# A change to a kernel

A Trainium2 kernel in Tile. Each change is traced through the code before it is run; then its result is given, and at the end why.

## The inputs

From the reference program:

~~~python
D_MODEL = 1024
BATCH = 1
SEQ = 256
DEPTH = 2
GRID_W = 64
CTX_LEN = 256
HEAD_DIM = 128
FNET_GROUPS = 4
FNET_GROUP_DIM = 64
FNET_WIDTH = FNET_GROUPS * FNET_GROUP_DIM
GQA_Q_HEADS = 6
GQA_KV_HEADS = 2
GQA_GROUP = GQA_Q_HEADS // GQA_KV_HEADS
AB_IN_WIDTH = FNET_WIDTH + (GQA_Q_HEADS + 2 * GQA_KV_HEADS) * HEAD_DIM
AB_OUT_WIDTH = FNET_WIDTH + GQA_Q_HEADS * HEAD_DIM
ROPE_THETA = 10000.0
Q_BLOCK = 128
NA_HEADS = 8
NA_WIDTH = NA_HEADS * HEAD_DIM
NA_KH = 8
NA_KW = 16
NA_ROWS_PER_BLOCK = Q_BLOCK // GRID_W
NEG_INF = -1e30
N_EXPERTS = 64
TOP_K = 8
EXPERT_DIM = 256
SHARED_DIM = 256
ROUTE_SCALE = 2.5
MOE_BLOCK = 128
DN_ALPHA = (2 * DEPTH) ** 0.25
DN_BETA = (8 * DEPTH) ** -0.25
N_EVEN = (DEPTH + 1) // 2
N_ODD = DEPTH // 2
LN_EPS = 1e-6
RMS_EPS = 1e-6
kernel_name = "hybrid_fourier_gqa_natten_moe_deepnorm"
_drawn_inputs = setup_inputs
def setup_inputs(seed: int = 0) -> dict:
    key = jax.random.key(seed)
    ks = iter(jax.random.split(key, 32))
    D = D_MODEL
    def nrm(shape, scale):
        return jax.random.normal(next(ks), shape, jnp.float32) * scale
    return {
        "x": nrm((BATCH, SEQ, D), 1.0),
        "c": nrm((BATCH, D), 1.0),
        "ctx": nrm((BATCH, CTX_LEN, D), 1.0),
        "c_ctx": nrm((D,), 1.0),
        "w_mod": nrm((DEPTH, D, 6 * D), 0.5 * D ** -0.5),
        "b_mod": nrm((DEPTH, 6 * D), 0.02),
        "ln1_g": 1.0 + nrm((DEPTH, D), 0.05),
        "ln1_b": nrm((DEPTH, D), 0.02),
        "ln2_g": 1.0 + nrm((DEPTH, D), 0.05),
        "ln2_b": nrm((DEPTH, D), 0.02),
        "ab_w_in": nrm((N_EVEN, D, AB_IN_WIDTH), D ** -0.5),
        "ab_w_fnet": nrm((N_EVEN, FNET_GROUPS, FNET_GROUP_DIM, FNET_GROUP_DIM), FNET_GROUP_DIM ** -0.5),
        "ab_q_norm": 1.0 + nrm((N_EVEN, HEAD_DIM), 0.05),
        "ab_k_norm": 1.0 + nrm((N_EVEN, HEAD_DIM), 0.05),
        "ab_w_out": nrm((N_EVEN, AB_OUT_WIDTH, D), AB_OUT_WIDTH ** -0.5 * DN_BETA),
        "na_w_in": nrm((N_ODD, D, 3 * NA_WIDTH), D ** -0.5),
        "na_rpb": nrm((N_ODD, NA_HEADS, 2 * NA_KH - 1, 2 * NA_KW - 1), 0.5),
        "na_w_out": nrm((N_ODD, NA_WIDTH, D), NA_WIDTH ** -0.5 * DN_BETA),
        "moe_w_router": nrm((DEPTH, D, N_EXPERTS), D ** -0.5),
        "moe_bias": nrm((DEPTH, N_EXPERTS), 0.01),
        "moe_w_gate": nrm((DEPTH, N_EXPERTS, D, EXPERT_DIM), D ** -0.5),
        "moe_w_up": nrm((DEPTH, N_EXPERTS, D, EXPERT_DIM), D ** -0.5),
        "moe_w_down": nrm((DEPTH, N_EXPERTS, EXPERT_DIM, D), EXPERT_DIM ** -0.5 * DN_BETA),
        "sh_w_gate": nrm((DEPTH, D, SHARED_DIM), D ** -0.5),
        "sh_w_up": nrm((DEPTH, D, SHARED_DIM), D ** -0.5),
        "sh_w_down": nrm((DEPTH, SHARED_DIM, D), SHARED_DIM ** -0.5 * DN_BETA),
    }
def setup_inputs(seed=0):
    import zlib
    import numpy as np
    out = dict(_drawn_inputs(seed))
    spreads = {}
    factors = {'ctx': 3.64, 'ab_q_norm': 8.0, 'ab_k_norm': 8.0, 'na_rpb': 8.0}
    for name, (base, spread) in spreads.items():
        noise = np.random.default_rng([zlib.crc32(name.encode()), seed]).standard_normal(out[name].shape)
        drawn = base * np.exp(spread * noise) if base else spread * noise
        out[name] = __import__('jax').numpy.asarray(drawn.astype(out[name].dtype))
    for name, factor in factors.items():
        out[name] = (out[name] * factor).astype(out[name].dtype)
    return out
~~~

## The kernel

This version passes the check below.

~~~python
import math
from contextlib import ExitStack
import numpy as np
import concourse.bass as bass
import concourse.tile as tile
from concourse import mybir
from concourse.bass import ds
from concourse._compat import with_exitstack
F32 = mybir.dt.float32
F32R = mybir.dt.float32r
BF = mybir.dt.bfloat16
I32 = mybir.dt.int32
AF = mybir.ActivationFunctionType
OP = mybir.AluOpType
AX = mybir.AxisListType
PSUM = bass.MemoryType.PSUM
DRAM = bass.MemoryType.DRAM
D = 1024
NTOK = 256
HD = 128
NE = 64
NJ = 8
FF = 256
ALPHA = 4.0 ** 0.25
EPS = 1e-6
SCALE = HD ** -0.5
RSCALE = 2.5
FAR = 4096.0
MAXB = 96
NK4 = 13
GRP = 2
SG = 8
PLAN = [(3, 33, 14), (3, 5, 28)]
def _jobs(ns, nb, npair):
    big = [(r,) for r in range(ns + nb)]
    pair = [(ns + nb + 2 * k, ns + nb + 2 * k + 1) for k in range(npair)]
    out, big = big[:ns], big[ns:]
    nb, done = len(big), 0
    n = nb + npair
    for i in range(n):
        if big and (not pair or done * n <= i * nb):
            out.append(big.pop(0))
            done += 1
        else:
            out.append(pair.pop(0))
    return out
JOBS = [_jobs(*p) for p in PLAN]
@with_exitstack
def tile_block(ctx: ExitStack, tc: tile.TileContext, I, out):
    nc = tc.nc
    V, A, G, T, S = nc.vector, nc.scalar, nc.gpsimd, nc.tensor, nc.sync
    const = ctx.enter_context(tc.tile_pool(name="const", bufs=1))
    wp = ctx.enter_context(tc.tile_pool(name="wp", bufs=1))
    keep = ctx.enter_context(tc.tile_pool(name="keep", bufs=1))
    pp = ctx.enter_context(tc.tile_pool(name="pp", bufs=8, space=PSUM))
    dp = ctx.enter_context(tc.tile_pool(name="dp", bufs=1, space=DRAM))
    def bank(dt=F32):
        return pp.tile([128, 512], dt, name="bank", tag="bank")
    def w16(shape, name="w16", dt=F32):
        return wp.tile(shape, dt, name=name, tag="w16", bufs=4)
    def w8(shape, name="w8"):
        return wp.tile(shape, F32, name=name, tag="w8", bufs=3)
    def k4(shape, name="k4", dt=F32):
        return keep.tile(shape, dt, name=name, tag="k4", bufs=NK4)
    def k2(shape, name="k2", dt=F32):
        return keep.tile(shape, dt, name=name, tag="k2", bufs=5)
    def t8(shape, name="t8", dt=F32R):
        return keep.tile(shape, dt, name=name, tag="t8", bufs=4)
    def rows(ap_1d, n, name="row"):
        r = k4([128, D], name)
        G.dma_start(r[:n], bass.AP(tensor=ap_1d.tensor, offset=ap_1d.offset, ap=[[0, n], [1, D]]))
        return r
    def split(o_h, o_l, src):
        A.copy(o_h, src)
        V.tensor_sub(o_l, src, o_h.bitcast(F32))
    def mm3(p, xh, xl, wh, wl, first, last):
        T.matmul(p, xh, wh, start=first, stop=False)
        T.matmul(p, xl, wh, start=False, stop=False)
        T.matmul(p, xh, wl, start=False, stop=last)
    class Stream:
        def __init__(self, ahead):
            self.items, self.n_load, self.n_work, self.ahead = [], 0, 0, ahead
        def add(self, load, work):
            self.items.append([load, work, None])
        def tick(self, n=1):
            for _ in range(n):
                if self.n_work == len(self.items):
                    return
                while self.n_load < min(self.n_work + self.ahead, len(self.items)):
                    it_ = self.items[self.n_load]
                    it_[2] = it_[0]()
                    self.n_load += 1
                it_ = self.items[self.n_work]
                it_[1](it_[2])
                it_[2] = None
                self.n_work += 1
        def drain(self):
            self.tick(len(self.items))
    ident = const.tile([128, 128], F32, name="ident")
    S.dma_start(ident, I["ident"])
    xt = []
    for t in range(4):
        x = k4([128, D], f"x{t}")
        src = I["x"] if t < 2 else I["ctx"]
        S.dma_start(x, src[0, (t % 2) * 128:(t % 2) * 128 + 128, :])
        xt.append(x)
    acc = {}
    cc = const.tile([16, 128], F32, name="cc")
    S.dma_start(cc[0:8], I["c"].rearrange("o (j p) -> (o j) p", p=128))
    S.dma_start(cc[8:16], I["c_ctx"].rearrange("(j p) -> j p", p=128))
    it = const.tile([128, 512], F32, name="it")
    G.iota(it, pattern=[[1, 512]], base=-int(FAR), channel_multiplier=0, allow_small_or_imprecise_dtypes=True)
    ib = const.tile([128, 128], BF, name="ib")
    G.iota(ib, pattern=[[1, 128]], base=1, channel_multiplier=0, allow_small_or_imprecise_dtypes=True)
    i96 = const.tile([64, MAXB], F32, name="i96")
    G.iota(i96, pattern=[[1, MAXB]], base=0, channel_multiplier=0, allow_small_or_imprecise_dtypes=True)
    pid = const.tile([128, 1], F32, name="pid")
    G.iota(pid, pattern=[[1, 1]], base=0, channel_multiplier=1, allow_small_or_imprecise_dtypes=True)
    dif = const.tile([128, 128], F32, name="dif")
    G.iota(dif, pattern=[[1, 128]], base=0, channel_multiplier=-1, allow_small_or_imprecise_dtypes=True)
    ub = const.tile([128, 128], BF, name="ub")
    V.tensor_scalar(ub, dif, 0.0, None, op0=OP.is_gt)
    uinc = const.tile([128, 128], F32, name="uinc")
    V.tensor_scalar(uinc, dif, 0.0, None, op0=OP.is_ge)
    onesb = const.tile([128, 128], BF, name="onesb")
    V.memset(onesb, 1.0)
    onesf = const.tile([128, 128], F32, name="onesf")
    V.memset(onesf, 1.0)
    epst = const.tile([128, 1], F32, name="epst")
    V.memset(epst, EPS)
    rkc = []
    for l in range(2):
        r = const.tile([64, 2], F32, name=f"rkc{l}")
        V.tensor_scalar(r[:, 0:1], pid[:64], PLAN[l][0] - 0.5, float(NE), op0=OP.is_gt, op1=OP.mult)
        V.tensor_scalar(r[:, 1:2], pid[:64], PLAN[l][0] - 0.5, 1e6, op0=OP.is_lt, op1=OP.mult)
        V.tensor_sub(r[:, 1:2], r[:, 1:2], pid[:64])
        rkc.append(r)
    sel = const.tile([128, 2], F32, name="sel")
    S.dma_start(sel, I["sel"])
    scT = const.tile([128, NJ, 32], F32, name="scT")
    V.memset(scT, 0.0)
    b0 = bank()
    T.transpose(b0[:, :16], cc, ident[:16, :16])
    A.activation(scT[:, :, 0:2].rearrange("p j s -> p s j"), b0[:, :16].rearrange("p (s j) -> p s j", s=2), AF.Silu)
    rowsd = dp.tile([2, 6, 2, D], F32, name="rowsd")
    rawd = dp.tile([2, 4, 2, D], F32, name="rawd")
    acol, bcol = {}, {}
    def columns(src, name):
        t = const.tile([8, 128], F32, name=name + "r")
        S.dma_start(t, src.rearrange("(j p) -> j p", p=128))
        p = bank()
        T.transpose(p[:, :8], t, ident[:8, :8])
        o = const.tile([128, NJ], F32, name=name + "c")
        V.tensor_copy(o, p[:, :8])
        return o
    def mod_mm(p, w, js):
        for j in js:
            g = j % 4
            T.matmul(p[32 * g:32 * g + 32], scT[:, j, :], w[:, j - js[0], :], start=j < 4, stop=j >= 4,
                     tile_position=(0, 32 * g))
    def mod_columns(l, raw, s, p):
        m = k2([128, 512], "mods")
        A.copy(m, p)
        q = bank()
        for k in range(4):
            T.matmul(q[:, 2 * k:2 * k + 2], m[:, k * 128:k * 128 + 128], sel, start=True, stop=True)
        V.tensor_copy(raw[:, s // 2, (s % 2) * 4:(s % 2) * 4 + 4, :], q[:, :8].rearrange("p (k s) -> p k s", s=2))
    def mod_bias(l):
        return columns(I["b_mod"][l, 0:D], f"bsh{l}"), columns(I["b_mod"][l, D:2 * D], f"bsc{l}")
    def mod_affine(l, raw, bsh, bsc):
        a = const.tile([128, NJ, 2], F32, name=f"acol{l}")
        b = const.tile([128, NJ, 2], F32, name=f"bcol{l}")
        V.tensor_add(b, raw[:, 0], bsh[:, :, None].to_broadcast([128, NJ, 2]))
        V.tensor_scalar(bsc, bsc, 1.0, None, op0=OP.add)
        V.tensor_add(a, raw[:, 1], bsc[:, :, None].to_broadcast([128, NJ, 2]))
        if l:
            g = columns(I["ln2_g"][l - 1], f"lg{l}")
            be = columns(I["ln2_b"][l - 1], f"lb{l}")
            tb = const.tile([128, NJ, 2], F32, name=f"tb{l}")
            V.tensor_mul(tb, a, be[:, :, None].to_broadcast([128, NJ, 2]))
            V.tensor_add(b, b, tb)
            V.tensor_mul(a, a, g[:, :, None].to_broadcast([128, NJ, 2]))
        acol[l], bcol[l] = a, b
    MODROW = {"g1": 0, "B2": 1, "A2": 2, "g2": 3, "lg": 4, "lb": 5}
    mwt = I["w_mod"].rearrange("l (j p) n -> l p j n", p=128)
    def mod_stream(st, l, slices, mp, raw=None):
        stt = {}
        def finish():
            m = mp.tile([16, 4, 128], F32, name="mt", tag="mt")
            G.dma_start(m, rawd[l].rearrange("q s (j p) -> (s j) q p", p=128))
            ln = mp.tile([16, 2, 128], F32, name="lnt", tag="lnt")
            bm = mp.tile([16, 4, 128], F32, name="bmt", tag="bmt")
            for sx in range(2):
                r = slice(8 * sx, 8 * sx + 8)
                G.dma_start(bm[r], I["b_mod"][l, 2 * D:].rearrange("(q j p) -> j q p", q=4, p=128))
                for q, nm in enumerate(("ln1_g", "ln1_b")):
                    G.dma_start(ln[r, q], I[nm][l].rearrange("(j p) -> j p", p=128))
            V.tensor_add(m, m, bm)
            V.tensor_scalar(m[:, 2], m[:, 2], 1.0, None, op0=OP.add)
            V.tensor_mul(bm[:, 0], ln[:, 1], m[:, 2])
            V.tensor_add(m[:, 1], m[:, 1], bm[:, 0])
            V.tensor_mul(m[:, 2], m[:, 2], ln[:, 0])
            V.tensor_scalar(ln, ln, ALPHA, None, op0=OP.mult)
            dst = rowsd[l].rearrange("q s (j p) -> (s j) q p", p=128)
            G.dma_start(dst[:, 0:4], m)
            G.dma_start(dst[:, 4:6], ln)
        def item(s, h):
            def load():
                w = w8([128, 4, 512])
                S.dma_start(w, mwt[l, :, 4 * h:4 * h + 4, s * 512:s * 512 + 512])
                return w
            def work(w):
                if h == 0:
                    stt["p"] = bank()
                p = stt["p"]
                mod_mm(p, w, range(4 * h, 4 * h + 4))
                if h == 0:
                    return
                if s < 4:
                    mod_columns(l, raw, s, p)
                    return
                m = k2([128, 512], "mods")
                A.copy(m, p)
                q = bank()
                T.matmul(q[:2], sel, m, start=True, stop=True)
                r = k2([2, 512], "modr")
                V.tensor_copy(r, q[:2])
                G.dma_start(rawd[l, (s - 4) // 2, :, (s % 2) * 512:(s % 2) * 512 + 512], r)
                if s == 11:
                    finish()
            return load, work
        for s in slices:
            for h in range(2):
                st.add(*item(s, h))
    def modrow(l, nm, s):
        return rows(rowsd[l, MODROW[nm], s], 128)
    def make_hT(l):
        hh, hl = [[t8([128, 4, 512], "hT") for _ in range(2)] for _ in range(2)]
        for j in range(NJ):
            p = bank()
            for t in range(4):
                T.transpose(p[:, t * 128:t * 128 + 128], xt[t][:, j * 128:j * 128 + 128], ident)
            f = k2([128, 512], "hTf")
            A.activation(f[:, :256], p[:, :256], AF.Identity, bias=bcol[l][:, j, 0:1], scale=acol[l][:, j, 0:1])
            V.tensor_scalar(f[:, 256:], p[:, 256:], acol[l][:, j, 1:2], bcol[l][:, j, 1:2],
                            op0=OP.mult, op1=OP.add)
            split(hh[j // 4][:, j % 4], hl[j // 4][:, j % 4], f)
        return lambda q, j, sl: (hh, hl)[q][j // 4][:, j % 4, sl]
    def normalize(x, pool):
        st = pool.tile([128, 2, 6], F32, name="st", tag="st", bufs=2)
        for k in range(2):
            V.bn_stats(st[:, k], x[:, k * 512:k * 512 + 512])
        mv = pool.tile([128, 4], F32, name="mv", tag="mv", bufs=2)
        V.bn_aggr(mv[:, 0:2], st.rearrange("p a b -> p (a b)"))
        A.activation(mv[:, 2:3], mv[:, 1:2], AF.Sqrt, bias=epst)
        V.reciprocal(mv[:, 2:3], mv[:, 2:3])
        V.tensor_scalar(x, x, mv[:, 0:1], mv[:, 2:3], op0=OP.subtract, op1=OP.mult)
    def softmax(p, nk, mixp, scale, bias=None):
        ps = k2([128, 512], "ps")
        if bias is not None:
            V.tensor_add(p[:, :256], p[:, :256], bias)
        mx = mixp.tile([128, 4], F32, name="mx", tag="mx", bufs=6)
        V.reduce_max(mx[:, 0:1], p[:, :nk], axis=AX.X)
        V.tensor_scalar(mx[:, 1:2], mx[:, 0:1], -scale, None, op0=OP.mult)
        A.activation(ps[:, :nk], p[:, :nk], AF.Exp, bias=mx[:, 1:2], scale=scale, accum_out=mx[:, 2:3])
        V.reciprocal(mx[:, 3:4], mx[:, 2:3])
        V.tensor_scalar(ps[:, :nk], ps[:, :nk], mx[:, 3:4], None, op0=OP.mult)
        return ps
    def transpose_P(ps, nk, PT, q0):
        n = nk // 128
        p = bank()
        for k in range(n):
            T.transpose(p[:, k * 128:k * 128 + 128], ps[:, k * 128:k * 128 + 128], ident)
        A.copy(PT[:, :n, q0:q0 + 128], p[:, :nk].rearrange("p (n q) -> p n q", q=128))
    def w_parts(shape, src):
        wh, wl = k4(shape, "wh", F32R), k4(shape, "wl", F32R)
        split(wh, wl, src)
        return wh, wl
    def project(w, out_mm, tick, n=4):
        ps = [bank() for _ in range(n)]
        for jj in range(0, NJ, 2):
            wh, wl = w_parts([128, 2, 512], w[:, jj:jj + 2, :])
            for i in range(n):
                for j in range(2):
                    out_mm(ps[i], i, jj + j, wh[:, j], wl[:, j])
            tick()
        return ps
    def token_major(h):
        def f(p, i, j, wh, wl):
            sl = slice(i * 128, i * 128 + 128)
            mm3(p, h(0, j, sl), h(1, j, sl), wh, wl, j == 0, j == NJ - 1)
        return f
    def channel_major(h, n):
        def f(p, i, j, wh, wl):
            c = slice(i * 128, i * 128 + 128)
            xh, xl = h(0, j, slice(0, n)), h(1, j, slice(0, n))
            mm3(p[:, :n], wh[:, c], wl[:, c], xh, xl, j == 0, j == NJ - 1)
        return f
    def w_out_stream(st, wo, store):
        W = wo.rearrange("(j p) n -> p j n", p=128)
        def item(n, h):
            def load():
                w = w8([128, 4, 512])
                S.dma_start(w, W[:, 4 * h:4 * h + 4, n * 512:n * 512 + 512])
                return w
            def work(w):
                if h == 0:
                    store[n] = [w16([128, NJ, 512], "wo", F32R) for _ in range(2)]
                for q in range(2):
                    sl = slice(4 * h + 2 * q, 4 * h + 2 * q + 2)
                    split(store[n][0][:, sl], store[n][1][:, sl], w[:, 2 * q:2 * q + 2])
            return load, work
        for n in range(2):
            for h in range(2):
                st.add(*item(n, h))
    def mixer_ab(mp, st, raw1):
        raw = const.tile([128, 2, NJ, 2], F32, name="raw0")
        bias = mod_bias(0)
        for s in range(4):
            w = w16([128, NJ, 512])
            S.dma_start(w, mwt[0, :, :, s * 512:s * 512 + 512])
            p = bank()
            mod_mm(p, w, range(NJ))
            mod_columns(0, raw, s, p)
        mod_affine(0, raw, *bias)
        wo = {}
        mod_stream(st, 0, range(4, 12), mp)
        w_out_stream(st, I["ab_w_out"][0], wo)
        mod_stream(st, 1, range(12), mp, raw1)
        W = I["ab_w_in"][0].rearrange("(j p) n -> p j n", p=128)
        ws = {}
        for n in (2, 1, 0):
            ws[n] = w16([128, NJ, 512])
            S.dma_start(ws[n], W[:, :, n * 512:n * 512 + 512])
        gn = mp.tile([128, 2, 128], F32, name="gn")
        for q, nm in enumerate(("ab_q_norm", "ab_k_norm")):
            ap = I[nm][0]
            G.dma_start(gn[:, q], bass.AP(tensor=ap.tensor, offset=ap.offset, ap=[[0, 128], [1, 128]]))
        cs = k2([128, 2, 2, 128], "cs")
        G.dma_start(cs, I["rope"].rearrange("(t p) k d -> p t k d", p=128))
        cg = k4([128, 2, 2, 2, 128], "cg")
        gsw = gn.rearrange("p q (h a i) -> p q h a i", h=2, a=2)
        for t in range(2):
            V.tensor_mul(cg[:, t, 0], gn, cs[:, t, 0:1].to_broadcast([128, 2, 128]))
            for q in range(2):
                d = cg[:, t, 1, q].rearrange("p (h a i) -> p h a i", h=2, a=2)
                c_ = cs[:, t, 1].rearrange("p (h a i) -> p h a i", h=2, a=2)
                for a in range(2):
                    V.tensor_mul(d[:, :, a], gsw[:, q, :, 1 - a], c_[:, :, a])
        h = make_hT(0)
        qkT = [k4([128, 2, 512], "qkT") for _ in range(4)]
        vf = [k4([128, 4, 256], "vf") for _ in range(2)]
        def heads(pj, t, q, h0, n):
            x = pj.rearrange("p (h d) -> p h d", d=128)
            tt = k4([128, 2, 512], "tt")
            t1, t2 = [tt[:, k, :n * 128].rearrange("p (h d) -> p h d", d=128) for k in range(2)]
            rr = mp.tile([128, 4], F32, name="rr", tag="rr", bufs=3)
            V.tensor_mul(t1, x, x)
            V.reduce_sum(rr[:, :n], t1, axis=AX.X)
            A.activation(rr[:, :n], rr[:, :n], AF.Sqrt, bias=epst, scale=1.0 / HD)
            V.reciprocal(rr[:, :n], rr[:, :n])
            V.tensor_mul(x, x, rr[:, :n, None].to_broadcast([128, n, 128]))
            if t < 2:
                V.tensor_mul(t1, x, cg[:, t, 0, q][:, None, :].to_broadcast([128, n, 128]))
                for hf in range(2):
                    for a in range(2):
                        o, i = hf * 64 + a * 32, hf * 64 + (1 - a) * 32
                        V.tensor_mul(t2[:, :, o:o + 32], x[:, :, i:i + 32],
                                     cg[:, t, 1, q, o:o + 32][:, None, :].to_broadcast([128, n, 32]))
                V.tensor_add(x, t1, t2)
            else:
                V.tensor_mul(x, x, gn[:, q:q + 1].to_broadcast([128, n, 128]))
            p = bank()
            for k in range(n):
                T.transpose(p[:, k * 128:k * 128 + 128], x[:, k], ident)
            for k in range(0, n, 2):
                A.copy(qkT[(h0 + k) // 2][:, :, t * 128:t * 128 + 128],
                       p[:, k * 128:k * 128 + 256].rearrange("p (h q) -> p h q", h=2))
        pend = []
        for n in (2, 1, 0):
            ps = project(ws[n], token_major(h), lambda: (st.tick(2), pend.pop(0)() if pend else None))
            for t in range(4):
                c0, nh = ((256, 2), (0, 4), (0, 2))[n]
                pj = k2([128, 512], "pj")
                if n == 0:
                    A.copy(vf[0][:, t], ps[t][:, :256])
                elif n == 2:
                    A.copy(vf[1][:, t], ps[t][:, 256:])
                A.copy(pj[:, :nh * 128], ps[t][:, c0:c0 + nh * 128])
                pend.append(lambda pj=pj, t=t, n=n, nh=nh: heads(pj[:, :nh * 128], t, int(n == 2), (0, 2, 6)[n], nh))
        for f in pend:
            f()
        yh, yl = [[t8([128, 4, 512], "yT") for _ in range(2)] for _ in range(2)]
        dft = k4([128, 2, 512], "dft")
        S.dma_start(dft, I["dft"].rearrange("(t p) n -> p t n", p=128))
        cd = mp.tile([64, 2, 64], F32, name="cd")
        G.dma_start(cd, I["dftc"].rearrange("k a b -> a k b"))
        wf = mp.tile([64, 4, 64], F32, name="wf")
        G.dma_start(wf, I["ab_w_fnet"][0].rearrange("g a b -> a g b"))
        bd = mp.tile([128, 2, 2, 128], F32, name="bd")
        V.memset(bd, 0.0)
        p = bank()
        for k in range(2):
            for g in range(4):
                hf = g % 2
                T.matmul(p[64 * hf:64 * hf + 64, (k * 2 + g // 2) * 64:(k * 2 + g // 2) * 64 + 64], cd[:, k, :],
                         wf[:, g, :], start=True, stop=True, tile_position=(0, 64 * hf))
        for hf in range(2):
            A.activation(bd[64 * hf:64 * hf + 64, :, :, 64 * hf:64 * hf + 64],
                         p[64 * hf:64 * hf + 64, 0:256].rearrange("p (k g d) -> p k g d", k=2, g=2), AF.Copy,
                         scale=1.0 / 128.0)
        ab = {}
        def fourier_a(gp):
            ab[gp] = k4([128, 2, 2, 256], "ab")
            for s in range(2):
                p = bank()
                for t in range(2):
                    T.matmul(p, vf[0][:, s * 2 + t, gp * 128:gp * 128 + 128], dft[:, t, :], start=t == 0, stop=t == 1)
                A.copy(ab[gp][:, :, s, :], p.rearrange("p (k n) -> p k n", k=2))
        def fourier_b(gp):
            p = bank()
            for k in range(2):
                T.matmul(p, bd[:, k, gp, :], ab[gp][:, k].rearrange("p s n -> p (s n)"), start=k == 0, stop=k == 1)
            split(yh[0][:, gp], yl[0][:, gp], p)
        PTs = {}
        def score(h, s, t):
            nk = 512 if s == 0 else 256
            p = bank()
            T.matmul(p[:, :nk], qkT[h // 2][:, h % 2, s * 256 + t * 128:s * 256 + t * 128 + 128],
                     qkT[3][:, h // 3, 512 - nk:512], start=True, stop=True)
            return softmax(p, nk, mp, SCALE)
        def attend(h, s, t, ps):
            n = 4 if s == 0 else 2
            if t == 0:
                PTs[0] = k4([128, 4, 256], "PT")
            PT = PTs[0]
            transpose_P(ps, n * 128, PT, t * 128)
            if t == 0:
                return
            p = bank()
            for k in range(n):
                T.matmul(p[:, :256], vf[1][:, 4 - n + k, (h // 3) * 128:(h // 3) * 128 + 128], PT[:, k, :],
                         start=k == 0, stop=k == n - 1)
            j, sl = 2 + h, slice(s * 256, s * 256 + 256)
            split(yh[j // 4][:, j % 4, sl], yl[j // 4][:, j % 4, sl], p[:, :256])
        units = [(h, s, t) for h in (2, 3, 4, 5, 0, 1) for s in range(2) for t in range(2)]
        extra = {2: lambda: fourier_a(0), 5: lambda: fourier_b(0), 8: lambda: fourier_a(1), 11: lambda: fourier_b(1)}
        sms = {}
        for i in range(len(units) + 2):
            if i < len(units):
                sms[i] = score(*units[i])
            st.tick()
            if i in extra:
                extra[i]()
            if i >= 2:
                attend(*units[i - 2], sms.pop(i - 2))
        return (lambda q, j, sl: (yh, yl)[q][j // 4][:, j % 4, sl]), wo
    def mixer_na(mp):
        W = I["na_w_in"][0].rearrange("(j p) n -> p j n", p=128)
        def load(c):
            w = w16([128, NJ, 512])
            S.dma_start(w, W[:, :, c * 512:c * 512 + 512])
            return w
        bt = []
        ws = {0: [load(2), load(0), load(4)]}
        for t in range(2):
            b = w8([128, 8, 256], name="bias")
            S.dma_start(b, I["na_bias"][t])
            bt.append(b)
        h = make_hT(1)
        yT = [k4([128, 4, 256], "yT") for _ in range(2)]
        kv, qT = {}, {}
        def fill(n, tick):
            kv[n] = w16([128, 8, 512], "kv")
            qT[n] = k4([128, 4, 256], "qT")
            wk, wq, wv = ws.pop(n)
            ps = project(wk, channel_major(h, 512), tick)
            for i in range(4):
                A.copy(kv[n][:, i], ps[i])
            if n == 0:
                ws[1] = [load(3)]
            ps = project(wq, channel_major(h, 256), tick)
            for i in range(4):
                A.activation(qT[n][:, i], ps[i][:, :256], AF.Copy, scale=SCALE)
            if n == 0:
                ws[1].append(load(1))
            ps = project(wv, token_major(h), tick)
            for i in range(4):
                A.copy(kv[n][:, 4 + i], ps[i])
            if n == 0:
                ws[1].append(load(5))
        PTs = {}
        def score(n, hh, t):
            p = bank()
            T.matmul(p, qT[n][:, hh, t * 128:t * 128 + 128], kv[n][:, hh], start=True, stop=True)
            return softmax(p, 512, mp, 1.0, bt[t][:, n * 4 + hh])
        def attend(n, hh, t, ps):
            if t == 0:
                PTs[0] = k4([128, 4, 256], "PT")
            PT = PTs[0]
            transpose_P(ps, 512, PT, t * 128)
            if t == 0:
                return
            p = bank()
            for k in range(4):
                T.matmul(p[:, :256], kv[n][:, 4 + k, hh * 128:hh * 128 + 128], PT[:, k, :], start=k == 0, stop=k == 3)
            A.copy(yT[n][:, hh], p[:, :256])
        def attention(n):
            units = [(n, hh, t) for hh in range(4) for t in range(2)]
            sms = {}
            for i in range(len(units) + 2):
                if i < len(units):
                    sms[i] = score(*units[i])
                if i >= 2:
                    attend(*units[i - 2], sms.pop(i - 2))
                yield
        fill(0, lambda: None)
        g = attention(0)
        fill(1, lambda: next(g, None))
        for _ in g:
            pass
        wo = []
        for n in range(2):
            w = w16([128, NJ, 512])
            S.dma_start(w, I["na_w_out"][0].rearrange("(j p) n -> p j n", p=128)[:, :, n * 512:n * 512 + 512])
            wo.append(w)
        pend = []
        def part(t, n, j):
            T.matmul(pos_[t][n], yT[j // 4][:, j % 4, t * 128:t * 128 + 128], wo[n][:, j, :], start=j == 0,
                     stop=j == NJ - 1)
        pos_ = [[bank(), bank()] for _ in range(2)]
        todo = [(t, n, j) for t in range(2) for n in range(2) for j in range(4)]
        for _ in attention(1):
            for _ in range(2):
                if todo:
                    part(*todo.pop(0))
        for a_ in todo:
            part(*a_)
        def out_of(t):
            for n in range(2):
                for j in range(4, 8):
                    part(t, n, j)
            return pos_[t]
        return out_of
    def norm_h2(l, t, ps, rw_, mp):
        g1, A2, B2, lg, lb = rw_
        x = xt[t]
        for n in range(2):
            sl = slice(n * 512, n * 512 + 512)
            tmp = k2([128, 512], "tmp")
            V.tensor_mul(tmp, ps[n], g1[:, sl])
            V.scalar_tensor_tensor(x[:, sl], x[:, sl], ALPHA, tmp, op0=OP.mult, op1=OP.add)
        normalize(x, mp)
        h2 = k4([128, D], "h2")
        V.tensor_mul(h2, x, A2)
        hp = k4([128, NJ, 128], "hp")
        V.tensor_add(hp.rearrange("t j p -> t p j"), h2.rearrange("t (p j) -> t p j", j=NJ),
                     B2.rearrange("t (p j) -> t p j", j=NJ))
        G.tensor_mul(x, x, lg)
        G.tensor_add(x, x, lb)
        S.dma_start(h2d[t * 128:t * 128 + 128, :], hp.rearrange("t j p -> t (j p)"))
        if l == 0:
            S.dma_start(xd[t * 128:t * 128 + 128, :], x)
        return hp
    def transpose_h2(hp):
        hT = k4([128, NJ, 128], "h2T")
        for q in range(2):
            p = bank()
            for j in range(4):
                T.transpose(p[:, j * 128:j * 128 + 128], hp[:, q * 4 + j], ident)
            A.copy(hT[:, q * 4:q * 4 + 4], p.rearrange("p (j q) -> p j q", j=4))
        return hT
    h2d = dp.tile([512, D], F32, name="h2d")
    xd = dp.tile([512, D], F32, name="xd")
    def moe(l, out_of, nt, mp):
        n2 = nt * 128
        NS, NB, NP = PLAN[l]
        def load_gu(g_ap, u_ap):
            w = w16([128, 2, NJ, FF])
            S.dma_start(w[:, 0], g_ap.rearrange("o (p j) n -> p (o j) n", j=NJ))
            S.dma_start(w[:, 1], u_ap.rearrange("o (p j) n -> p (o j) n", j=NJ))
            return w
        def load_dn(d_ap):
            w = w8([128, 2, D])
            S.dma_start(w, d_ap.rearrange("o (p j) n -> p (o j) n", j=2))
            return w
        def expert(r):
            e = slice(r, r + 1)
            if r >= NS:
                e = ds(S.value_load(ordi[0:1, r:r + 1], min_val=0, max_val=NE - 1), 1)
            w = load_gu(I["moe_w_gate"][l, e], I["moe_w_up"][l, e])
            return [[lambda j, w=w: w[:, :, j, :]], load_dn(I["moe_w_down"][l, e]), w]
        rw = k2([128, NJ, NE], "rw")
        S.dma_start(rw, I["moe_w_router"][l].rearrange("(p j) n -> p j n", j=NJ))
        rb = mp.tile([128, NE], F32, name="rb")
        S.dma_start(rb, bass.AP(tensor=I["moe_bias"].tensor, offset=I["moe_bias"][l].offset, ap=[[0, 128], [1, NE]]))
        sh = []
        for nm in ("sh_w_gate", "sh_w_up"):
            w = w8([128, NJ, FF])
            S.dma_start(w, I[nm][l].rearrange("(p j) n -> p j n", j=NJ))
            sh.append(w)
        shared = [[lambda j: sh[0][:, j, :], lambda j: sh[1][:, j, :]], load_dn(I["sh_w_down"][l:l + 1])]
        M = mp.tile([128, nt, NE], BF, name="M")
        wT = k2([64, 4, 128], "wT")
        h2T = []
        def route(t, hp):
            h2T.append(transpose_h2(hp))
            p = bank()
            for j in range(NJ):
                T.matmul(p[:, :NE], h2T[t][:, j], rw[:, j, :], start=j == 0, stop=j == NJ - 1)
            sg = mp.tile([128, NE], F32, name="sg", tag="sg", bufs=2)
            A.activation(sg, p[:, :NE], AF.Sigmoid)
            se = mp.tile([128, NE], F32, name="se", tag="se")
            V.tensor_add(se, sg, rb)
            t8_ = mp.tile([128, 8], F32, name="t8_", tag="t8_", bufs=2)
            V.max(out=t8_, in_=se)
            mr = mp.tile([128, NE], F32, name="mr", tag="mr")
            V.match_replace(out=mr, in_to_replace=t8_, in_values=se, imm_value=-1e30)
            V.tensor_tensor(M[:, t], mr, se, op=OP.not_equal)
            ss = mp.tile([128, 2], F32, name="ss", tag="ss", bufs=2)
            V.scalar_tensor_tensor(sg, sg, 1.0, M[:, t], op0=OP.mult, op1=OP.mult, accum_out=ss[:, 0:1])
            V.reciprocal(ss[:, 1:2], ss[:, 0:1])
            V.tensor_scalar(sg, sg, ss[:, 1:2], RSCALE, op0=OP.mult, op1=OP.mult)
            p = bank()
            T.transpose(p[:NE, :128], sg, ident)
            A.copy(wT[:, t], p[:NE, :128])
        hps = {}
        rw_ = {}
        lgb = [modrow(l, nm, 0) for nm in ("lg", "lb")]
        for t in range(nt):
            if t % 2 == 0:
                rw_ = [modrow(l, nm, t // 2) for nm in ("g1", "A2", "B2")] + lgb
            ps = out_of(t)
            if t:
                route(t - 1, hps.pop(t - 1))
            hps[t] = norm_h2(l, t, ps, rw_, mp)
        route(nt - 1, hps.pop(nt - 1))
        rk = mp.tile([64, 8], F32, name="rk")
        p = bank()
        for t in range(nt):
            T.matmul(p[:NE, 0:1], M[:, t], onesb[:, 0:1], start=t == 0, stop=t == nt - 1)
        V.scalar_tensor_tensor(rk[:, 0:1], p[:NE, 0:1], rkc[l][:, 0:1], rkc[l][:, 1:2], op0=OP.mult, op1=OP.add)
        p = bank()
        T.transpose(p[:NE, :NE], rk[:, 0:1].to_broadcast([64, 64]), ident[:64, :64])
        gt = mp.tile([64, 64], F32, name="gt")
        V.tensor_scalar(gt, p[:NE, :NE], rk[:, 0:1], None, op0=OP.is_gt)
        V.reduce_sum(rk[:, 1:2], gt, axis=AX.X)
        perm = mp.tile([64, 64], F32, name="perm")
        V.tensor_scalar(perm, i96[:, :64], rk[:, 1:2], None, op0=OP.is_equal)
        p = bank()
        T.matmul(p[0:1, 0:64], pid[:64], perm, start=True, stop=True)
        T.matmul(p[:64, 64:65], perm, pid[:64], start=True, stop=True)
        ordi = mp.tile([1, 64], I32, name="ordi")
        V.tensor_copy(ordi, p[0:1, 0:64])
        V.tensor_copy(rk[:, 2:3], p[:64, 64:65])
        wt = mp.tile([128, nt, NE, 5], BF, name="wt")
        wr = k2([128, nt, NE], "wr")
        pos = mp.tile([128, nt, NE], F32, name="pos")
        p = bank()
        for t in range(nt):
            T.matmul(p[:, t * NE:t * NE + NE], wT[:, t], perm, start=True, stop=True)
        V.tensor_copy(wr, p[:, :nt * NE].rearrange("p (t e) -> p t e", t=nt))
        V.tensor_scalar(M, wr, 0.0, None, op0=OP.is_gt)
        def running(dst, m):
            p = bank()
            for t in range(nt):
                o = p[:, t * NE:t * NE + NE]
                for u in range(t):
                    T.matmul(o, onesb, m[:, u], start=u == 0, stop=False)
                T.matmul(o, ub, m[:, t], start=t == 0, stop=True)
            V.scalar_tensor_tensor(dst, p[:, :nt * NE].rearrange("p (t e) -> p t e", t=nt), 1.0, m,
                                   op0=OP.add, op1=OP.mult)
        running(pos, M)
        V.tensor_copy(wt[:, :, :, 0], wr)
        V.tensor_sub(wr, wr, wt[:, :, :, 0])
        V.tensor_copy(wt[:, :, :, 1], wr)
        V.tensor_sub(wr, wr, wt[:, :, :, 1])
        V.tensor_copy(wt[:, :, :, 2], wr)
        for t in range(nt):
            V.tensor_copy(wt[:, t, :, 3], pid.to_broadcast([128, NE]))
            V.memset(wt[:, t, :, 4], t * 128.0 - FAR)
        jobs = JOBS[l]
        njob = len(jobs)
        wsl = mp.tile([128, njob], F32, name="wsl")
        tok = mp.tile([128, njob], F32, name="tok")
        idx = mp.tile([128, njob], I32, name="idx")
        def slot_info(p, n, w_, t_, i_):
            sl = mp.tile([128, SG, 5], F32, name="sl", tag="sl", bufs=2)
            V.tensor_copy(sl[:, :n], p[:, :n * 5].rearrange("p (j k) -> p j k", k=5))
            V.reduce_sum(w_, sl[:, :n, 0:3], axis=AX.X)
            V.tensor_add(t_, sl[:, :n, 3], sl[:, :n, 4])
            V.tensor_scalar(i_, t_, FAR, None, op0=OP.add)
        def slots(j0):
            j1 = min(j0 + SG, njob)
            p = bank()
            for j in range(j0, j1):
                rs = jobs[j]
                for t in range(nt):
                    oh = mp.tile([128, 128], BF, name="oh", tag="oh", bufs=4)
                    o = p[:, (j - j0) * 5:(j - j0) * 5 + 5]
                    if len(rs) == 1:
                        V.tensor_scalar(oh, ib, pos[:, t, rs[0]:rs[0] + 1], None, op0=OP.is_equal)
                        T.matmul(o, oh, wt[:, t, rs[0], :], start=t == 0, stop=t == nt - 1)
                    else:
                        for h, r in enumerate(rs):
                            V.tensor_scalar(oh[:, 64 * h:64 * h + 64], ib[:, :64], pos[:, t, r:r + 1],
                                            None, op0=OP.is_equal)
                            T.matmul(o[64 * h:64 * h + 64], oh[:, 64 * h:64 * h + 64], wt[:, t, r, :],
                                     start=t == 0, stop=t == nt - 1, tile_position=(0, 64 * h))
            slot_info(p, j1 - j0, wsl[:, j0:j1], tok[:, j0:j1], idx[:, j0:j1])
        def act_mul(p, w, passes):
            a = mp.tile([128, FF], F32, name="a", tag="k1", bufs=5)
            s = mp.tile([128, FF], F32, name="s", tag="k1", bufs=5)
            A.activation(s, p[:, :FF], AF.Silu)
            V.scalar_tensor_tensor(a, s, w, p[:, FF:], op0=OP.mult, op1=OP.mult)
            pt = bank()
            for j in range(2):
                T.transpose(pt[:, j * 128:j * 128 + 128], a.rearrange("s (p j) -> s j p", j=2)[:, j], ident)
            src = pt[:, :256].rearrange("p (j s) -> p j s", j=2)
            if passes == 4:
                aT = mp.tile([128, 2, 128], F32, name="aT", tag="k1", bufs=5)
                A.copy(aT, src)
                return aT
            hl = [mp.tile([128, 2, 128], F32R, name="aT" + n, tag="k1", bufs=5) for n in "hl"]
            split(hl[0], hl[1], src)
            return hl
        def half(h, n_half):
            if n_half == 1:
                return slice(0, 128), {}
            return slice(64 * h, 64 * h + 64), {"tile_position": (0, 64 * h)}
        def gate_up(xT, ws):
            p = bank()
            for q in range(len(ws[0][0])):
                c = slice(0, 512) if len(ws[0][0]) == 1 else slice(q * FF, q * FF + FF)
                for j in range(NJ):
                    for h in range(len(ws)):
                        sl, kw = half(h, len(ws))
                        T.matmul(p[sl, c], xT[:, j, sl], ws[h][0][q](j), start=j == 0, stop=j == NJ - 1, **kw)
            return p
        def down(aT, ws):
            ps = []
            for n in range(2):
                p = bank()
                for j in range(2):
                    for h in range(len(ws)):
                        sl, kw = half(h, len(ws))
                        T.matmul(p[sl], aT[:, j, sl], ws[h][1][:, j, n * 512:n * 512 + 512], start=j == 0,
                                 stop=j == 1, **kw)
                ps.append(p)
            return ps
        def gate_up3(x, w):
            p = bank()
            for jj in range(0, NJ, 2):
                wh, wl = w_parts([128, 2, 2, FF], w[2][:, :, jj:jj + 2, :])
                for j in range(2):
                    J = jj + j
                    mm3(p, x[0][:, J, :], x[1][:, J, :], wh[:, :, j, :], wl[:, :, j, :], J == 0, J == NJ - 1)
            return p
        def down3(aT, w):
            ps = [bank(), bank()]
            for j in range(2):
                wh, wl = w_parts([128, D], w[1][:, j, :])
                for n in range(2):
                    r = slice(n * 512, n * 512 + 512)
                    mm3(ps[n], aT[0][:, j, :], aT[1][:, j, :], wh[:, r], wl[:, r], j == 0, j == 1)
            return ps
        slots(0)
        one = onesf[:, 0:1]
        for t in range(nt):
            aT = act_mul(gate_up(h2T[t], [shared]), one, 4)
            acc[t] = k4([128, D], f"acc{t}")
            for n, p in enumerate(down(aT, [shared])):
                V.tensor_copy(acc[t][:, n * 512:n * 512 + 512], p)
        xgs = [k4([128, D], f"xg{i}") for i in range(2)]
        for x in xgs:
            V.memset(x, 0.0)
        def gather(x, idx_col):
            G.indirect_dma_start(out=x, out_offset=None, in_=h2d[:n2, :],
                                 in_offset=bass.IndirectOffsetOnAxis(ap=idx_col, axis=0),
                                 bounds_check=n2 - 1, oob_is_err=False)
        def slots_T(x, passes):
            if passes == 3:
                xT = [k4([128, NJ, 128], "xT", F32R) for _ in range(2)]
            else:
                xT = k4([128, NJ, 128], "xT")
            for q in range(2):
                p = bank()
                for j in range(4):
                    T.transpose(p[:, j * 128:j * 128 + 128], x[:, (q * 4 + j) * 128:(q * 4 + j) * 128 + 128], ident)
                src = p.rearrange("p (j s) -> p j s", j=4)
                if passes == 3:
                    split(xT[0][:, q * 4:q * 4 + 4], xT[1][:, q * 4:q * 4 + 4], src)
                else:
                    A.copy(xT[:, q * 4:q * 4 + 4], src)
            return xT
        def place(ps, t_col):
            yy = t8([128, 2, D], "yy")
            ss = k2([128, 512], "ss", F32R)
            for n in range(2):
                r = slice(n * 512, n * 512 + 512)
                split(yy[:, 0, r], yy[:, 1, r], ps[n])
            V.tensor_scalar(ss[:, :n2], it[:, :n2], t_col, None, op0=OP.is_equal)
            return yy, ss
        def scatter(grp):
            for t in range(nt):
                for n in range(2):
                    r = slice(n * 512, n * 512 + 512)
                    p = bank()
                    for k, (yy, ss) in enumerate(grp):
                        for q in range(2):
                            T.matmul(p, ss[:, t * 128:t * 128 + 128], yy[:, q, r], start=k == 0 and q == 0,
                                     stop=k == len(grp) - 1 and q == 1)
                    V.tensor_add(acc[t][:, r], acc[t][:, r], p)
                    yield
        passes = [3 if l == 0 and len(rs) == 1 else 4 for rs in jobs]
        for j in range(2):
            gather(xgs[j], idx[:, j:j + 1])
        grp, sc = [], iter(())
        n_piece = -(-2 * nt // GRP)
        with tc.manual_schedule(engines={mybir.EngineType.SP}):
            xT = slots_T(xgs[0], passes[0])
            for j in range(njob):
                rs = jobs[j]
                ws = [expert(r) for r in rs]
                if j % SG == SG // 2 and j - j % SG + SG < njob:
                    slots(j - j % SG + SG)
                p = gate_up3(xT, ws[0]) if passes[j] == 3 else gate_up(xT, ws)
                if j + 2 < njob:
                    gather(xgs[j % 2], idx[:, j + 2:j + 3])
                for _ in range(n_piece // 2):
                    next(sc, None)
                aT = act_mul(p, wsl[:, j:j + 1], passes[j])
                if j + 1 < njob:
                    xT = slots_T(xgs[(j + 1) % 2], passes[j + 1])
                ps = down3(aT, ws[0]) if passes[j] == 3 else down(aT, ws)
                for _ in range(n_piece - n_piece // 2):
                    next(sc, None)
                grp.append(place(ps, tok[:, j:j + 1]))
                if len(grp) == GRP or j == njob - 1:
                    for _ in sc:
                        pass
                    sc, grp = scatter(grp), []
            for _ in sc:
                pass
        OV = mp.tile([128, nt, NE], BF, name="OV")
        opos = k2([128, nt, NE], "opos")
        r1 = NS + NB
        V.tensor_scalar(OV[:, :, :r1], pos[:, :, :r1], 128.0, None, op0=OP.is_gt)
        V.tensor_scalar(OV[:, :, r1:], pos[:, :, r1:], 64.0, None, op0=OP.is_gt)
        running(opos, OV)
        p = bank()
        for t in range(nt):
            T.matmul(p[:NE, 0:1], OV[:, t], onesb[:, 0:1], start=t == 0, stop=t == nt - 1)
        tm = mp.tile([64, 4], F32, name="tm")
        for k in range(4):
            V.tensor_scalar(tm[:, k:k + 1], p[:NE, 0:1], k * 128.0, None, op0=OP.is_gt)
        V.reduce_sum(rk[:, 3:4], tm, axis=AX.X)
        p = bank()
        T.matmul(p[:NE, 0:1], uinc[:NE, :NE], rk[:, 3:4], start=True, stop=True)
        T.matmul(p[:, 1:2], onesf[:NE, :], rk[:, 3:4], start=True, stop=True)
        V.tensor_copy(rk[:, 4:5], p[:NE, 0:1])
        V.tensor_sub(rk[:, 5:6], rk[:, 4:5], rk[:, 3:4])
        nbk = mp.tile([1, 1], I32, name="nbk")
        V.tensor_copy(nbk, p[0:1, 1:2])
        ind = k2([64, 2, MAXB], "ind")
        for k in range(2):
            V.tensor_scalar(ind[:, k], i96, rk[:, 4 + k:5 + k], None, op0=OP.is_ge)
        V.tensor_sub(ind[:, 1], ind[:, 1], ind[:, 0])
        p = bank()
        T.matmul(p[:, 0:MAXB], rk[:, 2:3].to_broadcast([64, 128]), ind[:, 1], start=True, stop=True)
        T.matmul(p[:, 128:128 + MAXB], rk[:, 3:4].to_broadcast([64, 128]), ind[:, 0], start=True, stop=True)
        T.matmul(p[:, 256:256 + MAXB], pid[:64].to_broadcast([64, 128]), ind[:, 1], start=True, stop=True)
        blk = mp.tile([1, 2, MAXB], I32, name="blk")
        V.tensor_copy(blk[:, 0], p[0:1, 0:MAXB])
        V.tensor_copy(blk[:, 1], p[0:1, 256:256 + MAXB])
        nbase = mp.tile([128, MAXB], F32, name="nbase")
        V.tensor_scalar(nbase, it[:, :MAXB], FAR, None, op0=OP.add)
        V.tensor_sub(nbase, nbase, p[:, 128:128 + MAXB])
        V.tensor_scalar(nbase, nbase, 128.0, None, op0=OP.mult)
        n_blk = nc.values_load(nbk[0:1, 0:1], min_val=0, max_val=MAXB)
        with tc.For_i(0, n_blk) as i:
            ecol = mp.tile([1, 2], I32, name="ecol", tag="ecol")
            V.tensor_copy(ecol, blk[:, :, ds(i, 1)].rearrange("a b c -> a (b c)"))
            e = ds(S.value_load(ecol[:, 0:1], min_val=0, max_val=NE - 1), 1)
            r = ds(V.value_load(ecol[:, 1:2], min_val=0, max_val=NE - 1), 1)
            wg = load_gu(I["moe_w_gate"][l, e], I["moe_w_up"][l, e])
            w = [[lambda j: wg[:, :, j, :]], load_dn(I["moe_w_down"][l, e])]
            pc = mp.tile([128, nt], F32, name="pc", tag="pc")
            V.tensor_scalar(pc, opos[:, :, r].rearrange("p t o -> p (t o)"), nbase[:, ds(i, 1)], None,
                            op0=OP.subtract)
            wc = mp.tile([128, nt, 5], BF, name="wc", tag="wc")
            V.tensor_copy(wc, wt[:, :, r, :].rearrange("p t o k -> p t (o k)"))
            p = bank()
            for t in range(nt):
                oh = mp.tile([128, 128], BF, name="oh", tag="oh", bufs=4)
                V.tensor_scalar(oh, ib, pc[:, t:t + 1], None, op0=OP.is_equal)
                T.matmul(p[:, :5], oh, wc[:, t, :], start=t == 0, stop=t == nt - 1)
            w1 = mp.tile([128, 1], F32, name="w1", tag="w1")
            t1 = mp.tile([128, 1], F32, name="tk1", tag="tk1")
            i1 = mp.tile([128, 1], I32, name="i1", tag="i1")
            slot_info(p, 1, w1, t1, i1)
            gather(xgs[0], i1)
            p = gate_up(slots_T(xgs[0], 4), [w])
            for _ in scatter([place(down(act_mul(p, w1, 4), [w]), t1)]):
                pass
    def finish(l, nt, mp):
        for t in range(nt):
            if l == 0:
                xt[t] = k4([128, D], f"xr{t}")
                S.dma_start(xt[t], xd[t * 128:t * 128 + 128, :])
            x = xt[t]
            if t % 2 == 0:
                g2 = modrow(l, "g2", t // 2)
            V.tensor_mul(acc[t], acc[t], g2)
            V.tensor_add(x, x, acc[t])
            normalize(x, mp)
    def ln2_affine(l):
        lg, lb = rows(I["ln2_g"][l], 128), rows(I["ln2_b"][l], 128)
        for t in range(2):
            G.tensor_mul(xt[t], xt[t], lg)
            G.tensor_add(xt[t], xt[t], lb)
    st = Stream(2)
    raw1 = const.tile([128, 2, NJ, 2], F32, name="raw1")
    mix0 = ExitStack()
    mp = mix0.enter_context(tc.tile_pool(name="mix0", bufs=1))
    yT, wo = mixer_ab(mp, st, raw1)
    st.drain()
    mod_affine(1, raw1, *mod_bias(1))
    def out0(t):
        ps = [bank(), bank()]
        sl = slice(t * 128, t * 128 + 128)
        for j in range(NJ):
            for n in range(2):
                mm3(ps[n], yT(0, j, sl), yT(1, j, sl), wo[n][0][:, j], wo[n][1][:, j], j == 0, j == NJ - 1)
        return ps
    mix0.close()
    with tc.tile_pool(name="moe0", bufs=1) as mp:
        moe(0, out0, 4, mp)
        finish(0, 4, mp)
    with tc.tile_pool(name="mix1", bufs=1) as mp:
        out1 = mixer_na(mp)
        ln2_affine(0)
    with tc.tile_pool(name="moe1", bufs=1) as mp:
        moe(1, out1, 2, mp)
        finish(1, 2, mp)
        ln2_affine(1)
        for t in range(2):
            S.dma_start(out[0, t * 128:t * 128 + 128, :], xt[t])
def _shape_constants():
    c = {"ident": np.eye(128, dtype=np.float32)}
    sel = np.zeros((128, 2), np.float32)
    sel[0::32, 0] = 1.0
    sel[1::32, 1] = 1.0
    c["sel"] = sel
    half, nf = HD // 2, HD // 4
    inv = 10000.0 ** (-(2.0 / half) * np.arange(nf))
    inv = inv.astype(np.float32)
    t = np.arange(NTOK)
    rope = np.zeros((NTOK, 2, HD), np.float32)
    for h, pos in ((0, t // 64), (1, t % 64)):
        ang = (pos.astype(np.float32)[:, None] * inv).astype(np.float64)
        o = h * half
        rope[:, 0, o:o + nf] = rope[:, 0, o + nf:o + half] = np.cos(ang)
        rope[:, 1, o:o + nf] = -np.sin(ang)
        rope[:, 1, o + nf:o + half] = np.sin(ang)
    c["rope"] = rope
    a = 2 * np.pi * (np.outer(t, t) % NTOK) / NTOK
    c["dft"] = np.concatenate([np.cos(a), np.sin(a)], 1).astype(np.float32)
    k = np.arange(64)
    a = 2 * np.pi * (np.outer(k, k) % 64) / 64
    c["dftc"] = np.stack([np.cos(a), -np.sin(a)]).astype(np.float32)
    return c
def _bias_layout(rpb):
    rows, cols, kh, kw = 4, 64, 4, 16
    q = np.arange(NTOK)
    qr, qc = q // cols, q % cols
    dr = np.clip(qr[None, :] - qr[:, None] + 7, 0, 14)
    dc = np.clip(qc[None, :] - qc[:, None] + 15, 0, 30)
    rs = np.clip(qr - kh // 2, 0, rows - kh)
    cs = np.clip(qc - kw // 2, 0, cols - kw)
    ok = ((qr[None, :] >= rs[:, None]) & (qr[None, :] < rs[:, None] + kh)
          & (qc[None, :] >= cs[:, None]) & (qc[None, :] < cs[:, None] + kw))
    b = rpb[0][:, dr, dc]
    b = np.where(ok[None], b, np.float32(-1e30)).astype(rpb.dtype)
    return np.ascontiguousarray(b.reshape(8, 2, 128, NTOK).transpose(1, 2, 0, 3))
_INS = ["x", "c", "ctx", "c_ctx", "w_mod", "b_mod", "ln1_g", "ln1_b", "ln2_g", "ln2_b", "ab_w_in", "ab_w_fnet",
        "ab_q_norm", "ab_k_norm", "ab_w_out", "na_w_in", "na_w_out", "moe_w_router", "moe_bias", "moe_w_gate",
        "moe_w_up", "moe_w_down", "sh_w_gate", "sh_w_up", "sh_w_down"]
def kernel(**inputs):
    import concourse.bacc as bacc
    from concourse.bass_utils import run_bass_kernel_spmd
    nc = bacc.Bacc("TRN2", target_bir_lowering=False, num_devices=1)
    host = {n: np.ascontiguousarray(inputs[n]) for n in _INS}
    host["na_bias"] = _bias_layout(np.asarray(inputs["na_rpb"]))
    host.update(_shape_constants())
    arrays, I = {}, {}
    for n, a in host.items():
        arrays[f"in_{n}_dram"] = a
        I[n] = nc.dram_tensor(f"in_{n}_dram", a.shape, mybir.dt.from_np(a.dtype), kind="ExternalInput").ap()
    out = nc.dram_tensor("out_0_dram", (1, NTOK, D), F32, kind="ExternalOutput").ap()
    with tile.TileContext(nc) as tc:
        tile_block(tc, I, out)
    r = run_bass_kernel_spmd(nc, [arrays], core_ids=[0])
    return r.results[0]["out_0_dram"]
~~~

## The check

Each version is built for the chip and then run in the instruction-level simulator with its race detector on. The run must end, and the outputs must be finite and agree with the reference within bounds. A version can fail by a data race, a semaphore race, a deadlock, NaN or inf, wrong values, a read of memory that it has not written, or a refusal by the build. The simulator fills memory that was never written with NaN and refuses most reads of bytes that still belong to an earlier tile. Tile gives a tile its slot at its first write; tiles of one tag take their slots in the order in which the code first writes them, while other ready work may be reordered; a deadlock over slots is found when the kernel is built.

## Change 1, to the kernel above

~~~diff
--- before.py
+++ after.py
@@ -817,7 +817,7 @@
             gather(xgs[j], idx[:, j:j + 1])
         grp, sc = [], iter(())
         n_piece = -(-2 * nt // GRP)
-        with tc.manual_schedule(engines={mybir.EngineType.SP}):
+        if True:
             xT = slots_T(xgs[0], passes[0])
             for j in range(njob):
                 rs = jobs[j]
@@ -919,6 +919,7 @@
         for t in range(2):
             G.tensor_mul(xt[t], xt[t], lg)
             G.tensor_add(xt[t], xt[t], lb)
+    ctx.enter_context(tc.manual_schedule())
     st = Stream(2)
     raw1 = const.tile([128, 2, NJ, 2], F32, name="raw1")
     mix0 = ExitStack()
~~~

### Trace

1. The diff, hunk by hunk.
- Hunk 1: `with tc.manual_schedule(engines={mybir.EngineType.SP}):` around the expert loop in `moe` becomes `if True:`. No tile, index or shape changes.
- Hunk 2: `ctx.enter_context(tc.manual_schedule())` is added before `st = Stream(2)`. No engine set is given, and it lives on the outer `ctx`, so it covers both mixers, both `moe` calls and both `finish` calls. It touches these tags, among others, indirectly: `w16` (4 slots), `w8` (3), `k4` (13), `k2` (5), `t8` (4), `bank` (8).

2. Hunk 1. The removed context held only SP to code order. Does its removal free SP? The new context opens before `moe` is called and `ctx` closes at the end of `tile_block`, so SP remains inside a manual region. By the argument's absence, Activation, Vector, TensorE and Pool join it. The builder's source for `manual_schedule` is not printed; its name and its former narrow use point to issue in the order written.

3. Consequence to test. While Tile orders an engine, a write that waits for a slot can be passed by other ready work. In code order it cannot. So for each tag: does any point in code order need more live tiles than slots, with the freeing reader written later on the same engine?

4. `k4` in `mixer_ab`. Live: `xt` 4, `cg` 1, `qkT` 4, `vf` 2, making 11. `w_parts` takes `wh` and `wl`, making 13 at most. The next pair, or `tt` from `heads`, needs at most slots freed by instructions already written before it. It fits at 13.

5. `k2` in the projections. After one project four `pj` are pending. In the next, a tick runs the stream first: `mods` is the fifth, then `r = k2([2, 512], "modr")` would be the sixth. The only reader of `mods`, `T.matmul(q[:2], sel, m, ...)`, stands before the `modr` write, so that slot frees first. `cs` was last read while building `cg`. This closes.

6. `w16` in `mixer_ab`, first part. Four `mod_mm` weights are read at once after loading and free. Then `for n in (2, 1, 0): ws[n] = w16(...)` loads three tiles. The order of first writes is ws[2], ws[1], ws[0], followed by the `wo` tiles.

7. When are the `wo` tiles written? `mod_stream(st, 0, range(4, 12), mp)` adds 8 slices × 2 = items 0–15. `w_out_stream` adds items 16–19. Each `project` ticks after jj = 0, 2, 4, 6 with `st.tick(2)`, so 8 items:
- n=2: items 0–7.
- n=1: items 8–15.
- n=0: items 16, 17 after jj=0; items 18, 19 after jj=2.

8. Trip n=0, jj=0. Item 16 has h=0 and makes `store[0]`, two `w16` tiles. Live: ws[0], wo0-high, wo0-low = 3; ws[2] and ws[1] have ended. It fits.

9. Trip n=0, jj=2. Item 18 has h=0 and makes `store[1]`, two more. Live: ws[0], wo0-high, wo0-low, wo1-high = 4, and wo1-low is the fifth for `bufs=4`. The two `store[0]` tiles are read again only by `out0`, much later, so only ws[0] can free a slot.

10. Does ws[0] have readers after this point? Yes: `w_parts([128, 2, 512], w[:, jj:jj + 2, :])` at jj=4 and jj=6. Each runs `split`, whose `V.tensor_sub(o_l, src, o_h.bitcast(F32))` reads ws[0] on Vector. The first write of wo1-low is also a `V.tensor_sub`, from item 18, and stands earlier in Vector's code order. It waits for ws[0]; ws[0] waits for two Vector instructions behind it. This is a cycle on one in-order engine, independent of timing.

11. Why does the passing version escape it? The same five tiles appear there, but Vector is free: the splits of jj=4 and jj=6 are ready work that can go ahead of the waiting write. The difference is exactly what hunk 2 removes.

12. Other places. Could a race precede this? Manual order changes issue order; nothing in the hunks removes dependency tracking, so semaphores should remain. Stream loads on `w8` run two ahead with 3 slots, and each item's reader is written before the load that needs its slot, so SP does not block there. In `mixer_na`, `ws[1].append(load(5))` follows the last use of the earlier weights and adds no nearer fault. `mixer_na` lies beyond step 10 anyway.

13. Weighing. The `w16` cycle at item 18 is certain on every schedule that keeps Vector in code order, and it is the first slot exhaustion found. Slot deadlocks are found at build, ahead of any value check. The remaining doubt is whether a bare `manual_schedule()` covers Vector. The forecast is a deadlock over `w16` slots.

Verdict before the run: it deadlocks (chance of passing: 6 in 100).

### Result

The version deadlocked.

~~~text
DeadlockException: Deadlock detected!
Tile w8_979 (needed by I-980, InstDMACopy from kernel.py::210) is waiting for a slot of tag 'w8' (without tag= or offset=, a tile's tag is its name) of pool 'wp' (bufs=3); all of that tag's slots are held by w8_863, w8_917, w8_925.
Tile wo_920 (needed by I-922, InstTensorTensor from kernel.py::75) is waiting for a slot of tag 'w16' of pool 'wp' (bufs=4); all of that tag's slots are held by w16_225, wo_857, wo_858, wo_919.
If the tiles on a line above must be live at the same time, raise bufs= for their tag or give some of them another tag.
  line 1002, in kernel: with tile.TileContext(nc) as tc:
~~~

## Trying a fix

Step 9 found it: `wo_920` is the fifth `w16` tile behind `w16_225` (ws[0]), `wo_857`, `wo_858` and `wo_919`. The `w8` line follows from that block. Queuing `w_out_stream` last moves the `wo` writes past ws[0]'s last split while keeping code order everywhere.

~~~diff
--- before.py
+++ after.py
@@ -326,6 +326,6 @@
         wo = {}
         mod_stream(st, 0, range(4, 12), mp)
+        mod_stream(st, 1, range(12), mp, raw1)
         w_out_stream(st, I["ab_w_out"][0], wo)
-        mod_stream(st, 1, range(12), mp, raw1)
         W = I["ab_w_in"][0].rearrange("(j p) n -> p j n", p=128)
         ws = {}
~~~

The 24 projection ticks now take items 0 to 23, all modulation work; the `wo` items become 40 to 43, inside the 26 attention ticks, when all four `w16` slots are free. Four pending `pj` plus `mods` still fit five `k2` slots; in attention three `ps`, `mods` and `modr` make five. Recounting `k4`, `w8`, `t8` and `bank` in code order finds no excess. A slot fault hidden in the loops is the remaining risk. Chance of passing: 85 in 100.

The patched version passed the check.

The run confirms that the patched order builds and passes with `manual_schedule()` kept on all engines it covers; it was not run on a chip. Hunk 1 was not tested alone. The patch cures the fault and adds no ordering call. It gives up splitting the `wo` weights during the last projection. The forecast's "all four `w16` slots are free" holds at item 40; item 42 finds two taken by `store[0]` and fills the rest.

## Why change 1 failed

The deciding rule is that a tile takes its slot at its first write and holds it until its last use. Once Vector keeps code order, a read on Vector that must free a slot for a write on Vector has to stand before that write. Before the change, Vector was free to run the later splits of `ws[0]` first. The body of `manual_schedule` is not printed; that a bare call covers Vector is read from the result.

On a chip. The build stops while the instructions are being ordered, so no program exists and nothing reaches a chip.

The trace in hindsight. Steps 8 to 10 decided it and hold.

Step 12 is false in "so SP does not block there": the message has an SP load waiting for a `w8` slot. The readers do stand earlier in code, but one of them likely belongs to the stuck split, so that slot never frees. This wait is a consequence and went away with the `w16` cycle.

Steps 2, 3 and 11 rested on the unprinted body of `manual_schedule`. The result settles the doubt left in step 13, since a bare call evidently covers Vector. The patched version showed no second fault.

To carry over. When a change pins a compute engine to code order, count each tag's live tiles at every first write, and check that at least one slot can free without waiting for the write that needs it. The reads that free it must not stand behind that write on the same engine, nor wait for it through another engine or tile.
